# A change to a kernel

A Trainium2 kernel in raw Bass. Each change is traced through the code before it is run; then its result is given, and at the end why.

## The inputs

From the reference program:

~~~python
D_MODEL = 1024
BATCH = 1
SEQ = 1024
DEPTH = 1
N_MEM = 256
GDN_HEADS = 4
GDN_HEAD_DIM = 128
GDN_CONV = 4
GDN_CHUNK = 64
SWA_HEADS = 8
SWA_HEAD_DIM = 64
DILATED_BRANCHES = ((128, 1), (512, 4), (2048, 16))
SWA_BLOCK = 128
MEM_HEADS = 4
MEM_HEAD_DIM = D_MODEL // MEM_HEADS
D_FF = 2816
EPS = 1e-6
GDN_W = GDN_HEADS * GDN_HEAD_DIM
SWA_W = SWA_HEADS * SWA_HEAD_DIM
MIX_W = GDN_W + SWA_W
IN_SIZES = (GDN_W, GDN_W, GDN_W, GDN_W, GDN_HEADS, GDN_HEADS, SWA_W, SWA_W, SWA_W)
IN_COLS = sum(IN_SIZES)
IN_SPLITS = tuple(int(c) for c in np.cumsum(IN_SIZES)[:-1])
kernel_name = "hybrid_gdn_dilated_alibi_macaron_sandwich"
_drawn_inputs = setup_inputs
def setup_inputs(seed: int = 0) -> dict:
    key = jax.random.key(seed)
    ks = iter(jax.random.split(key, 40))
    nrm = lambda shape, fan_in: jax.random.normal(next(ks), shape, jnp.float32) * (fan_in ** -0.5)
    gain = lambda n: 1.0 + 0.05 * jax.random.normal(next(ks), (DEPTH, n), jnp.float32)
    x = jax.random.normal(next(ks), (BATCH, SEQ, D_MODEL), jnp.float32)
    mem = jax.random.normal(next(ks), (BATCH, N_MEM, D_MODEL), jnp.float32)
    a_log = jnp.log(jax.random.uniform(next(ks), (DEPTH, GDN_HEADS), jnp.float32, 1.0, 16.0))
    dt = jnp.exp(jax.random.uniform(next(ks), (DEPTH, GDN_HEADS), jnp.float32,
                                    np.log(1e-3), np.log(1e-1)))
    dt_bias = dt + jnp.log(-jnp.expm1(-dt))
    return {
        "x": x,
        "mem": mem,
        "ffn1_pre_g": gain(D_MODEL),
        "ffn1_w_gate": nrm((DEPTH, D_MODEL, D_FF), D_MODEL),
        "ffn1_w_up": nrm((DEPTH, D_MODEL, D_FF), D_MODEL),
        "ffn1_w_down": nrm((DEPTH, D_FF, D_MODEL), D_FF),
        "ffn1_post_g": gain(D_MODEL),
        "mix_pre_g": gain(D_MODEL),
        "w_in": nrm((DEPTH, D_MODEL, IN_COLS), D_MODEL),
        "gdn_conv_w": nrm((DEPTH, GDN_CONV, 3 * GDN_W), GDN_CONV),
        "gdn_a_log": a_log,
        "gdn_dt_bias": dt_bias,
        "gdn_norm_g": gain(GDN_HEAD_DIM),
        "w_out": nrm((DEPTH, MIX_W, D_MODEL), MIX_W),
        "mix_post_g": gain(D_MODEL),
        "mem_pre_g": gain(D_MODEL),
        "mem_kv_g": gain(D_MODEL),
        "mem_wq": nrm((DEPTH, D_MODEL, D_MODEL), D_MODEL),
        "mem_wk": nrm((DEPTH, D_MODEL, D_MODEL), D_MODEL),
        "mem_wv": nrm((DEPTH, D_MODEL, D_MODEL), D_MODEL),
        "mem_wo": nrm((DEPTH, D_MODEL, D_MODEL), D_MODEL),
        "mem_post_g": gain(D_MODEL),
        "ffn2_pre_g": gain(D_MODEL),
        "ffn2_w_gate": nrm((DEPTH, D_MODEL, D_FF), D_MODEL),
        "ffn2_w_up": nrm((DEPTH, D_MODEL, D_FF), D_MODEL),
        "ffn2_w_down": nrm((DEPTH, D_FF, D_MODEL), D_FF),
        "ffn2_post_g": gain(D_MODEL),
    }
def setup_inputs(seed=0):
    import zlib
    import numpy as np
    out = dict(_drawn_inputs(seed))
    spreads = {}
    factors = {'ffn2_pre_g': 2.937, 'ffn2_post_g': 4.208}
    for name, (base, spread) in spreads.items():
        noise = np.random.default_rng([zlib.crc32(name.encode()), seed]).standard_normal(out[name].shape)
        drawn = base * np.exp(spread * noise) if base else spread * noise
        out[name] = __import__('jax').numpy.asarray(drawn.astype(out[name].dtype))
    for name, factor in factors.items():
        out[name] = (out[name] * factor).astype(out[name].dtype)
    return out
~~~

## The kernel

This version passes the check below. Parts that the changes do not touch are left out, as marked.

~~~python
from contextlib import ExitStack
import math
import concourse.bass as bass
from concourse import mybir
F32 = mybir.dt.float32
F32R = mybir.dt.float32r
I32 = mybir.dt.int32
ACT = mybir.ActivationFunctionType
ALU = mybir.AluOpType
AXX = mybir.AxisListType.X
P = 128
D = 1024
S = 1024
NMEM = 256
KT = D // P
TOK = 512
HALVES = S // TOK
TT = TOK // P
# ... lines 19 to 32 left out
NBANK = 4
# ... lines 34 to 131 left out
def hybrid_layer(nc, t):
    ctx = ExitStack()
    with ctx:
# ... lines 135 to 144 left out
        def sem(name):
            return ctx.enter_context(nc.semaphore(name))
# ... lines 147 to 149 left out
        XB = 18432
# ... lines 151 to 157 left out
        AR = CZ + 32 * K
        cursor[0] = AR + 32 * K
        xbuf = at("xbuf", [P, TT, D], XB)
# ... lines 161 to 168 left out
        w_raw = at("w_raw", [P, RING, D], WR)
        w_hi = at("w_hi", [P, RING, D], WH, F32R)
        w_lo = at("w_lo", [P, RING, D], WL, F32R)
# ... lines 172 to 178 left out
        res_hc = at("res_hc", [P, TT, D], HC)
        oT = at("oT", [P, TT, D], OT)
        res_cz = at("res_cz", [P, TT, D], CZ)
        memx = at("memx", [P, TT, D], CZ)
        km_made = at("km_made", [P, KT, NMEM], OT)
        vm_made = (at("vm_made_hi", [P, 2, D], OT + 8 * K, F32R), at("vm_made_lo", [P, 2, D], CZ + 8 * K, F32R))
# ... lines 185 to 194 left out
        fg_end = at("fg_end", [P, TT, D], AR)
        grow_z = at("grow_z", [P, D], CZ + 16 * K)
        junk_z = at("junk_z", [P, D], CZ + 20 * K)
        grow_a = at("grow_a", [P, D], AR + 20 * K)
        junk_a = at("junk_a", [P, D], AR + 24 * K)
        grow_c = at("grow_c", [P, D], HC)
        junk_c = at("junk_c", [P, D], HC + 4 * K)
        ident = small("ident", [P, P])
        ones = small("ones", [P, P])
        tri_u = small("tri_u", [P, P])
        m_lvl = small("m_lvl", [P, 1 + len(LEVELS), P])
        state = small("state", [P, GH, GD])
        g_pre = small("g_pre", [P, 5, KT])
        conv_w = small("conv_w", [P, 12, 4])
        carry = small("carry", [P, 12, 3])
        ngain = small("ngain", [P, 1])
        dt_row = small("dt_row", [P, GH])
        neg_a = small("neg_a", [P, GH])
        ssq_pre = small("ssq_pre", [P, 34])
        rs_pre = small("rs_pre", [P, 34])
        ssq_post = small("ssq_post", [P, 32])
        rs_post = small("rs_post", [P, 32])
        ssq_end = small("ssq_end", [P, 8])
        half_pow = small("half_pow", [P, 8])
        own = small("own", [P, 2, 2, TT, 2, 2])
        oth = small("oth", [P, 2, 2, TT, 2, 2])
        A = [ctx.enter_context(nc.psum_tensor(f"acc{b}", [P, 512], F32)) for b in range(NBANK)]
        SB = [ctx.enter_context(nc.psum_tensor(f"side{b}", [P, 512], F32)) for b in range(4)]
        def scratch(name, shape, dt=F32):
            return nc.dram_tensor(name, shape, dt, kind="Internal").ap()
        x_dram = scratch("x_dram", (S, D))
        q_dram = scratch("q_dram", (HALVES, 2, 4, P, TOK), F32R)
        k_dram = scratch("k_dram", (HALVES, 2, 4, P, TOK), F32R)
        v_dram = scratch("v_dram", (HALVES, TT, P, AH * AD))
        km_dram = scratch("km_dram", (P, KT, NMEM))
        vm_dram = scratch("vm_dram", (2, P, 2, D), F32R)
        bias_dram = scratch("bias_dram", (AH, P, BW))
        stat_dram = scratch("stat_dram", (AH // 2, 2, TOK, 4))
        RES = (oT, oT, res_hc, oT, res_cz, res_cz, oT, res_cz)
        R_OF_Q = {3: 0, 4: 1, 5: 2, 6: 3, 7: 4, 8: 5}
        HALF_OF_R = (0, 1, 0, 0, 1, 1, 0, 1)
        XN = (memx, xbuf, xbuf, oT, oT, oT, oT, res_cz, res_cz)
        OPER = (ha, hb, ha, hb, ha, hc, ha, hb, hb)
# ... lines 238 to 244 stand in the diff
            nt = PRE_TILES[q] if q is not None else TT
            steps = []
            for s in range(nt + (3 if r is not None and q is not None else 1)):
                steps += [s] + [REST] * (BETWEEN.get(q, 0) if 1 <= s <= 3 else 0)
            return steps + [REST] * SLACK.get(q, 0)
        def norm_ticks(r, q):
            return len(norm_steps(r, q))
        gain_in = [sem("gain_in_mem"), sem("gain_in_ffn1")]
        const_in = sem("const_in")
        mem_in = [sem(f"mem_in{k}") for k in range(2)]
# ... lines 255 to 260 stand in the diff
        w_landed = [sem(f"w_landed{k}") for k in range(RING)]
        w_hi_ok = sem("w_hi_ok")
        w_lo_ok = sem("w_lo_ok")
        pe_done = sem("pe_done")
        acc_act = sem("acc_act")
        acc_dve = sem("acc_dve")
        act_hi_ok = sem("act_hi_ok")
        act_lo_ok = sem("act_lo_ok")
        dve_seq = sem("dve_seq")
        pre_ssq = sem("pre_ssq")
        pre_v = sem("pre_v")
        pre_rs = sem("pre_rs")
        pre_xn = sem("pre_xn")
        pre_tr = sem("pre_tr")
        pre_hi = sem("pre_hi")
        pre_lo = sem("pre_lo")
        post_ssq = sem("post_ssq")
        post_v = sem("post_v")
        post_rs = sem("post_rs")
        post_x = sem("post_x")
        end_ssq = sem("end_ssq")
        end_fg = sem("end_fg")
        end_sum = sem("end_sum")
        conv_ok = sem("conv_ok")
        conv_silu = sem("conv_silu")
        z_ok = sem("z_ok")
        qk_hi_ok = sem("qk_hi_ok")
        slot_stored = [sem(f"slot_stored{k}") for k in range(4)]
        kv_made = sem("kv_made")
        vm_hi_ok = sem("vm_hi_ok")
        mem_kv_in = sem("mem_kv_in")
        km_in = [sem("km_in0"), sem("km_in1")]
        vm_in = sem("vm_in")
        bias_made = sem("bias_made")
        bias_stored = [sem("bias_stored0"), sem("bias_stored1")]
        delta = {n: sem("d_" + n) for n in (
            "ab_psum", "ab_sbuf", "ab_exp", "g_ready", "g_sums", "g_spread", "g_exp",
# ... lines 298 to 364 left out
        def out_cols(n, a=0):
            return slice(256 * (n % 2) + a * AD, 256 * (n % 2) + (a + 1) * AD)
# ... lines 367 to 381 left out
        def _(sp):
# ... lines 383 to 400 left out
            def cols(w, base, n):
                for j in range(n):
                    load(cview, wcols(w, base + j * P))
            def gdn_in():
                cols(t["w_in"], 0, 12)
                load(lambda b, i: cview(b, i)[:, :, 0:8], wcols(t["w_in"], AB0, 8))
            def z_in():
                cols(t["w_in"], 12 * P, GH)
            def qk_in():
                cols(t["w_in"], QB0, 6)
            def kv_in():
                cols(t["w_in"], QB0 + 6 * P, 2)
# ... lines 413 to 418 left out
            for k in range(TT):
                sp.dma_start(xbuf[:, k, :], t["x"][0][k * P:(k + 1) * P, :]).then_inc(x_first[k], 16)
# ... lines 421 to 438 left out
            cols(t["mem_wq"], 0, KT)
# ... lines 440 to 448 left out
            cols(t["mem_wq"], 0, KT)
# ... lines 450 to 459 left out
        def _(pool):
            job = [None]
            def tick(n=1):
                for _ in range(n):
                    if job[0] is not None:
                        next(job[0], None)
            def finish():
                if job[0] is not None:
# ... lines 468 to 499 left out
            def x_load(src, h):
                for k in range(TT):
                    rows = slice((h * TT + k) * P, (h * TT + k + 1) * P)
                    pool.dma_start(xbuf[:, k, :], src[rows, :]).then_inc(x_in[k], 16)
            def roots(ssq, rs, n, own, done):
                pool.tensor_scalar(rs[:, n:n + 1], ssq[:, n:n + 1], 1.0 / D, EPS, ALU.mult, ALU.add).then_inc(own, 1)
                pool.wait_ge(own, n + 1)
                pool.tensor_tensor(rs[:, n:n + 1], rs[:, n:n + 1], half_pow[:, 0:1], ALU.pow).then_inc(done, 1)
            def norm(r, q):
                nt = PRE_TILES[q] if q is not None else TT
                off = 2 if r is not None else 0
                for s in norm_steps(r, q):
                    if r is not None:
                        if s == 0:
                            pool.dma_start(GROW[r][:], t[POST_GAIN[r]][0].partition_broadcast(P)).then_inc(grow_in, 16)
                        if s < nt:
                            pool.wait_ge(post_ssq, r * TT + s + 1)
                            roots(ssq_post, rs_post, r * TT + s, post_v, post_rs)
                        if 1 <= s <= nt:
                            k = s - 1
                            pool.wait_ge(post_x, r * TT + k + 1)
                            dst = x_dram if r < 6 else t["out"][0]
                            hrow = (HALF_OF_R[r] * TT + k) * P
                            pool.dma_start(dst[hrow:hrow + P, :], xbuf[:, k, :]).then_inc(x_stored[k], 16)
                    if q is not None and off <= s < nt + off:
# ... lines 525 to 528 left out
                if q is not None:
                    for k in range(KT // 2):
                        yield
            def x_next(src, h, r, q):
                pool.wait_ge(pre_xn, PRE_BASE[q] + PRE_TILES[q])
                if r is not None:
                    for k in range(TT):
                        pool.wait_ge(x_stored[k], 16 * (r + 1))
# ... lines 537 to 546 left out
            def biases():
                pool.wait_ge(attn["log_count"], TT)
                for hd in range(AH):
# ... lines 550 to 557 left out
                    pool.tensor_scalar(b, b, 8.0 * 2.0 ** -(hd + 1), 0.0, ALU.mult, ALU.add).then_inc(bias_made, 1)
                    pool.wait_ge(bias_made, 4 * hd + 3)
                    pool.tensor_tensor(b, b, lc[:, 3, :], ALU.add).then_inc(bias_made, 1)
# ... lines 561 to 594 left out
            def qk_load(h, hd):
                s = attn["qk_in0"] if hd % 2 == 0 else attn["qk_in1"]
                p, ch = hd // 2, slice((hd % 2) * AD, (hd % 2 + 1) * AD)
                for a in range(2):
                    rows = slice(a * AD, (a + 1) * AD)
# ... lines 600 to 603 left out
                for b in range(2):
                    for a in range(2):
                        rows = slice(a * AD, (a + 1) * AD)
# ... lines 607 to 635 left out
            def mixer(h):
# ... lines 637 to 643 left out
                for what, l, k in MIXER[h]:
                    n = h * TT + l
                    if what == "chunk":
                        cs = slice(l * 4, l * 4 + 4)
                        if k == 0:
                            pool.wait_ge(delta["sumsq"], 2 * n + 2)
                            pool.tensor_scalar(sm[:, 12, 4:8], sm[:, 10, 4:8], 1.0, EPS, ALU.mult, ALU.add).then_inc(delta["meansq"], 1)
# ... lines 651 to 662 left out
                        elif k == 3:
                            pool.wait_ge(delta["kS_qS"], n + 1)
                            pool.tensor_tensor(state[:], state[:], bc_h(sm[:, 5, cs]), ALU.mult).then_inc(delta["state_decayed"], 1)
# ... lines 666 to 674 left out
                    elif what == "load" and l == 0:
# ... lines 676 to 680 left out
                        if h:
                            pool.wait_ge(pre_xn, PRE_BASE[6] + TT)
                            for k2 in range(TT):
                                pool.wait_ge(x_stored[k2], 16 * 4)
# ... lines 685 to 757 left out
            for k in range(TT):
                pool.wait_ge(x_stored[k], 16 * 3)
# ... lines 760 to 766 left out
            pool.wait_ge(memo["out_lo"], 8)
            x_load(x_dram, 0)
            job[0] = mix_job
            tick(2 * sum(O0_SUB))
            pool.wait_ge(pe_done, DONE[START["kv1"] - 1])
            job[0] = norm(3, 6)
            for n in range(6):
                if n in (1, 2):
                    qkv_store(1, 5 + n)
                tick(2)
            for n in range(8, 12):
                qkv_store(1, n)
            finish()
            job[0] = mix_job
            finish()
            pool.wait_ge(attn["scores"], 2 * UNITS)
            x_next(x_dram, 1, 3, 6)
            pool.wait_ge(delta["mix_lo"], 4)
            for _ in norm(4, 7):
                pass
            pool.wait_ge(pre_tr, 8 * KT)
            pool.dma_start(km_all[:], km_dram).then_inc(mem_kv_in, 16)
            for k in range(TT):
                pool.wait_ge(x_stored[k], 16 * 5)
            for hd in range(MH):
                vm_load(1, hd)
            pool.wait_ge(memo["out_lo"], 16)
            x_load(x_dram, 1)
            for _ in norm(5, 8):
                pass
            x_next(x_dram, 0, 5, 8)
            pool.wait_ge(pre_tr, 9 * KT)
            for _ in norm(6, None):
                pass
            for k in range(TT):
                pool.wait_ge(x_stored[k], 16 * 7)
            x_load(x_dram, 1)
# ... lines 804 to 810 stand in the diff
                pool.tensor_scalar(ssq_post[:, n:n + 1], ssq_end[:, k:k + 1], 1.0, 4.0 * EPS, ALU.mult, ALU.add).then_inc(end_sum, 1)
            for k in range(TT):
                n = 7 * TT + k
                pool.wait_ge(end_ssq, TT + k + 1)
                pool.wait_ge(end_sum, TT)
                pool.tensor_tensor(rs_post[:, n:n + 1], ssq_end[:, TT + k:TT + k + 1], ssq_post[:, n:n + 1], ALU.add).then_inc(post_v, 1)
                pool.wait_ge(post_v, n + 1)
                pool.tensor_tensor(rs_post[:, n:n + 1], rs_post[:, n:n + 1], half_pow[:, 0:1], ALU.pow).then_inc(post_rs, 1)
                if k:
                    end_store(k - 1)
# ... lines 821 to 826 stand in the diff
            blk = [0]
            job = [None]
            def tick():
                if job[0] is not None:
                    next(job[0], None)
            def finish():
                if job[0] is not None:
                    for _ in job[0]:
                        pass
                job[0] = None
            def chain(*jobs):
                for j in jobs:
                    yield from j
            def bank_free(n):
                if n >= NBANK:
                    e, c = EV[n - NBANK]
                    pe.wait_ge(acc_act if e == "a" else acc_dve, c)
            def emptied(n):
                pe.wait_ge(acc_act, EVC[n][0])
                pe.wait_ge(acc_dve, EVC[n][1])
            def cgran_ab(op, sub):
                i = g[0]
                g[0] += 1
                xh, xl = op
                both_parts = cview(w_hi, i)
                pe.wait_ge(w_lo_ok, i + 1)
                bank_free(BANK[i])
                out = A[BANK[i] % NBANK]
                for k in range(KT):
                    pe.matmul(out[0:16, :], both_parts[:, k, 0:16], xh[:, k, :], start=(k == 0), stop=False)
                    done = pe.matmul(out[0:8, :], both_parts[:, k, 0:8], xl[:, k, :], start=False, stop=(k == KT - 1))
                    if k == KT - 1:
# ... lines 859 to 864 stand in the diff
                xh, xl = op
                hi, lo = cview(w_hi, i), cview(w_lo, i)
# ... lines 867 to 873 stand in the diff
                    if k == KT - 1:
                        done.then_inc(pe_done, 1)
                    if k in KCUT[sub]:
                        tick()
            def rgroup(op, n, tiles, subs, act0=None):
                xh, xl = op
                for j in range(n):
                    sub = subs[j] if isinstance(subs, tuple) else subs
                    i = g[0]
                    g[0] += 1
                    hi, lo = rview(w_hi, i), rview(w_lo, i)
                    pe.wait_ge(w_lo_ok, i + 1)
                    if act0 is not None:
                        pe.wait_ge(act_lo_ok, act0 + 2 * j + 2)
                    for tt in range(tiles):
                        if j == 0:
                            bank_free(BANK[i] + tt)
                        out = A[(BANK[i] + tt) % NBANK][:]
                        ts = slice(tt * P, (tt + 1) * P)
                        for k in range(2):
                            kk = 2 * j + k
                            pe.matmul(out, xh[:, kk, ts], hi[:, k, :], start=(kk == 0), stop=False)
                            pe.matmul(out, xl[:, kk, ts], hi[:, k, :], start=False, stop=False)
                            done = pe.matmul(out, xh[:, kk, ts], lo[:, k, :], start=False, stop=(kk == 2 * n - 1))
                        if j == n - 1 or tt == tiles - 1:
                            done.then_inc(pe_done, 1)
                        if any(c and c[-1] == tt for c in CUTS[tiles, sub]):
                            tick()
                    if any(not c for c in CUTS[tiles, sub]):
                        tick()
            def up(op, nb, sub):
                for _ in range(2 * nb):
                    cgran(op, sub)
                blk[0] += nb
            def dn(c, sub):
                for _ in range(2):
                    rgroup((act_hi, act_lo), CH[c] // 2, TT, sub, blk[0] - CH[c])
            def gdn_in(op, sub):
                for _ in range(12):
                    cgran(op, sub)
                cgran_ab(op, sub)
            def z_in(op, sub):
                for _ in range(GH):
                    cgran(op, sub)
            def qk_in(op, sub):
                for _ in range(6):
                    cgran(op, sub)
            def kv_in(op, sub):
                for _ in range(2):
# ... lines 923 to 929 stand in the diff
                if q is None:
                    return
                nt = PRE_TILES[q]
                for k in range(KT):
                    if k == 0:
                        pe.wait_ge(pre_xn, PRE_BASE[q] + nt)
                        if q == 6:
                            pe.wait_ge(delta["out_sbuf"], TT + 2)
                    elif k >= len(PRE_BANKS[q]):
                        pe.wait_ge(pre_lo, q * KT + k - 3)
                    for tt in range(nt):
                        tr = pe.transpose(PRE_BANKS[q][k % len(PRE_BANKS[q])][:, tt * P:(tt + 1) * P],
                                          XN[q][:, tt, k * P:(k + 1) * P], ident[:])
                    tr.then_inc(pre_tr, 1)
                    if k % 2:
                        yield
            def bias_job():
                for _ in range(BIAS_TICKS):
                    yield
            def mixer(h):
                def tok(n, l, b):
                    for hd in range(GH):
                        tr = pe.transpose(SB[b][:, hd * P:(hd + 1) * P], chunk_of(l, b)[:, hd, :], ident[:])
                    tr.then_inc(delta["tok_major"], 1)
                def output_tr(n, l):
                    pe.wait_ge(delta["out_normed"], n + 1)
                    for hd in range(GH):
                        tr = pe.transpose(SB[3][:, hd * P:(hd + 1) * P], chunk_of(l, 2)[:, hd, :], ident[:])
                    tr.then_inc(delta["outT_psum"], 1)
                def chunk(l, k):
                    n = h * TT + l
                    v, s = (k - LEVEL0) // 2, 2 ** ((k - LEVEL0) // 2 + 1) if k >= LEVEL0 else 0
                    if k == 0:
                        if l:
                            pe.wait_ge(delta["out_sbuf"], n)
                        else:
                            pe.wait_ge(delta["g_exp"], 2 * h + 1)
# ... lines 967 to 972 left out
                    elif k == 1:
# ... lines 974 to 976 left out
                        for hd in range(GH):
                            hs = slice(hd * P, (hd + 1) * P)
# ... lines 979 to 981 left out
                    elif k == 2:
# ... lines 983 to 987 left out
                        for hd in range(GH):
                            hs = slice(hd * P, (hd + 1) * P)
# ... lines 990 to 992 left out
                    elif k == 3:
                        pe.wait_ge(delta["T_first"], n + 1)
                        for hd in range(GH):
                            hs = slice(hd * P, (hd + 1) * P)
                            tr = pe.transpose(SB[0][:, hs], arena[:, T_, hs], ident[:])
                        tr.then_inc(delta["U_psum"], 1)
                    elif k < LEVEL0 + 12 and (k - LEVEL0) % 2 == 0:
# ... lines 1000 to 1005 left out
                        for hd in range(GH):
                            hs = slice(hd * P, (hd + 1) * P)
                            c0, c1 = slice(hd * P, hd * P + s), slice(hd * P + s, (hd + 1) * P)
# ... lines 1009 to 1014 left out
                        if v:
                            if v == 1:
                                pe.wait_ge(delta["out_decayed"], n + 1)
                            for hd in range(GH):
                                hs = slice(hd * P, (hd + 1) * P)
                                if s == P // 2:
                                    c0 = slice(hd * P, hd * P + s)
# ... lines 1022 to 1025 left out
                    elif k < LEVEL0 + 12:
# ... lines 1027 to 1032 left out
                        for hd in range(GH):
                            hs = slice(hd * P, (hd + 1) * P)
                            c0, c1 = slice(hd * P, hd * P + s), slice(hd * P + s, (hd + 1) * P)
# ... lines 1036 to 1044 left out
                    elif k == LEVEL0 + 12:
                        pe.wait_ge(delta["U_level"], 6 * n + 6)
                        for hd in range(GH):
                            hs = slice(hd * P, (hd + 1) * P)
                            mm = pe.matmul(SB[1][:, hs], arena[:, U_, hs], arena[:, R_, hs], start=True, stop=True)
                        mm.then_inc(delta["vnew_psum"], 1)
                    else:
# ... lines 1052 to 1055 left out
                        for hd in range(GH):
                            hs = slice(hd * P, (hd + 1) * P)
# ... lines 1058 to 1060 left out
                def qk(u):
# ... lines 1062 to 1070 left out
                    tile = slice(i * P, (i + 1) * P)
# ... lines 1072 to 1095 left out
                def pv(u):
# ... lines 1097 to 1099 left out
                    ch = slice((hd % 2) * AD, (hd % 2 + 1) * AD)
# ... lines 1101 to 1295 left out
            for tt in range(TT):
                bank_free(BANK[i] + tt)
                out = A[(BANK[i] + tt) % NBANK][:]
                ts = slice(tt * P, (tt + 1) * P)
# ... lines 1300 to 1308 left out
        def _(act):
# ... lines 1310 to 1314 left out
            def tick():
                if job[0] is not None:
                    next(job[0], None)
            def finish():
                if job[0] is not None:
# ... lines 1320 to 1357 left out
            def copy_out(n, val, dst, cols=TOK):
                if EV[n][0] == "a":
                    act.wait_ge(pe_done, val)
                    act.activation(dst, A[n % NBANK][:, 0:cols], ACT.Copy).then_inc(acc_act, 1)
            def cplain(n, sub, dst_of, cols=TOK, before=None):
                subs = sub if isinstance(sub, tuple) else (sub,) * n
                for j in range(n):
                    i = section(subs[j])
                    def out(i=i, j=j):
                        if before and EV[BANK[i]][0] == "a":
                            before(j)
                        copy_out(BANK[i], DONE[i], dst_of(j), cols)
                    pend[0] = out
            def rgroup(n, tiles, subs, dst_of, before=None, high=None):
                for j in range(n):
# ... lines 1373 to 1378 left out
                    def some(s, i=i, cut=cut):
                        for tt in cut[s]:
                            if before and EV[BANK[i] + tt][0] == "a":
                                before(tt)
                            if high:
                                act.wait_ge(pe_done, TILE0[i] + tt + 1)
                                act.activation(dst_of(tt), A[(BANK[i] + tt) % NBANK][:], ACT.Copy).then_inc(high, 1)
# ... lines 1386 to 1392 left out
            def up(j0, j1, sub):
                for j in range(j0, j1):
# ... lines 1395 to 1397 left out
                    def gate(i=i, b=b):
# ... lines 1399 to 1401 left out
                        act.activation(sg[:, b % 2, :], A[BANK[i] % NBANK][:], ACT.Silu).then_inc(acc_act, 1)
# ... lines 1403 to 1415 left out
            def gdn_in(h, sub):
                for j in range(12):
                    i = section(sub)
                    n = h * 12 + j
                    def raw(i=i, j=j, n=n):
# ... lines 1421 to 1423 left out
                        act.activation(raw_of(h, j)[:, 3:3 + TOK], A[BANK[i] % NBANK][:], ACT.Copy).then_inc(acc_act, 1)
# ... lines 1425 to 1430 left out
                def ab(i=i):
# ... lines 1432 to 1434 left out
                    act.activation(ab_of(h), A[BANK[i] % NBANK][0:16, :], ACT.Copy).then_inc(acc_act, 1)
                pend[0] = ab
            def z_in(sub):
                for j in range(GH):
                    i = section(sub)
                    def z(i=i, j=j):
                        act.wait_ge(pe_done, DONE[i])
                        act.activation(zT[:, j, :], A[BANK[i] % NBANK][:], ACT.Silu).then_inc(acc_act, 1)
                    pend[0] = z
            def qk_blocks(h, n0, n1, sub):
                for n in range(n0, n1):
                    i = section(sub)
                    def hi(i=i, n=n):
                        act.wait_ge(pe_done, DONE[i])
                        slot_free(act, h, 2 * (n % 2), n // 2)
                        act.activation(qk_slot(h, n, 0), A[BANK[i] % NBANK][:], ACT.Copy).then_inc(qk_hi_ok, 1)
# ... lines 1451 to 1456 left out
            def norm(r, q):
                nt = PRE_TILES[q] if q is not None else TT
                off = 2 if r is not None else 0
                h = HALF_OF_R[r] if r is not None else None
                for s in norm_steps(r, q):
                    if r is not None and s < nt:
# ... lines 1463 to 1468 left out
                        if q is not None and s > off:
# ... lines 1470 to 1472 left out
                    if q is not None and off <= s < nt + off:
# ... lines 1474 to 1479 left out
                        elif r is None:
                            act.wait_ge(x_in[k], 16 * x_turn(r, q))
                        else:
                            act.wait_ge(post_x, r * TT + k + 1)
                        if n:
                            act.wait_ge(pre_ssq, n)
                        if r is not None:
                            act.wait_ge(post_ssq, r * TT + min(s + 1, nt))
                        src = memx if q == 0 else xbuf
# ... lines 1489 to 1491 left out
                if q is None:
                    return
                w = nt * P
                for k in range(KT):
                    act.wait_ge(pre_tr, q * KT + k + 1)
                    act.activation(OPER[q][0][:, k, 0:w], PRE_BANKS[q][k % len(PRE_BANKS[q])][:, 0:w], ACT.Copy,
# ... lines 1498 to 1681 left out
            flush()
            finish()
            job[0] = mix_job
            ffn(0, 2, 3, oT, 3)
            finish()
            rows_to(res_cz, 4, 2)
            flush()
            job[0] = norm(4, 7)
            up(0, 4, 2)
            finish()
            cplain(KT, 2, lambda j: qm[1][:, j, :])
            flush()
            job[0] = memory(1)
            up(4, 6, 2)
            dn(2, 2, oT)
            finish()
            rows_to(res_cz, 4, 2)
            flush()
            job[0] = norm(5, 8)
            up(0, CH[3], 2)
            dn(3, 2, oT)
            finish()
            flush()
            job[0] = norm(6, None)
            ffn(0, 3, 2, res_cz)
            up(0, CH[3], 2)
            finish()
            rows_to(res_cz, 2, 2, halves=(0,))
            flush()
            turn0 = BANK[g[0]]
            g[0] += 2
            for ch in range(2):
                for k in range(TT):
                    act.wait_ge(acc_dve, EV[turn0 + (ch - 1) * TT + k][1])
                    act.wait_ge(post_ssq, 7 * TT)
                    if ch or k:
                        act.wait_ge(end_ssq, ch * TT + k)
# ... lines 1719 to 1724 stand in the diff
            blk = [0]
            job = [None]
            pend = [None, None]
            n_seq = [0]
            turn_of = {}
            def link(ins):
                n_seq[0] += 1
                ins.then_inc(dve_seq, 1)
                dve.wait_ge(dve_seq, n_seq[0])
            def tick():
                if job[0] is not None:
                    next(job[0], None)
            def finish():
                if job[0] is not None:
                    for _ in job[0]:
                        pass
                job[0] = None
            def chain(*jobs):
                for j in jobs:
                    yield from j
            def split(j):
                if j >= NG:
                    return
                dve.wait_ge(w_hi_ok, j + 1)
                if j in (START["gdn0"] + 12, START["gdn1"] + 12):
                    dve.tensor_tensor(cview(w_hi, j)[:, :, 8:16], cview(w_raw, j)[:, :, 0:8],
                                      cview(w_hi, j)[:, :, 0:8].bitcast(F32), ALU.subtract).then_inc(w_lo_ok, 1)
                else:
                    dve.tensor_tensor(w_lo[:, j % RING, :], w_raw[:, j % RING, :], w_hi[:, j % RING, :].bitcast(F32),
                                      ALU.subtract).then_inc(w_lo_ok, 1)
            def flush():
                first, second = pend
                pend[0] = pend[1] = None
                if first:
                    first()
                if second:
                    second()
# ... lines 1762 to 1776 left out
            def copy_out(n, val, dst, cols=TOK):
                if EV[n][0] == "d":
                    dve.wait_ge(pe_done, val)
                    dve.tensor_copy(dst, A[n % NBANK][:, 0:cols]).then_inc(acc_dve, 1)
            def cplain(n, sub, dst_of, cols=TOK, before=None):
                subs = sub if isinstance(sub, tuple) else (sub,) * n
                for j in range(n):
                    i = section(subs[j])
                    def out(i=i, j=j):
                        if before and EV[BANK[i]][0] == "d":
                            before(j)
                        copy_out(BANK[i], DONE[i], dst_of(j), cols)
# ... lines 1789 to 1805 left out
            def up(j0, j1, sub):
                for j in range(j0, j1):
# ... lines 1808 to 1811 left out
                    def mul(i=i, gi=gi, b=b):
# ... lines 1813 to 1816 left out
                        dve.tensor_tensor(prod[:, b % 2, :], A[BANK[i] % NBANK][:], sg[:, b % 2, :], ALU.mult).then_inc(acc_dve, 1)
# ... lines 1818 to 1823 left out
            def dn(c, sub, res, halves=(0, 1)):
                for ch in halves:
                    def put(tt, turn, val, ch=ch):
# ... lines 1827 to 1829 left out
                        else:
# ... lines 1831 to 1833 left out
                            dve.tensor_tensor(dst, A[turn % NBANK][:], dst, ALU.add).then_inc(acc_dve, 1)
# ... lines 1835 to 1840 left out
            def gdn_in(h, sub):
                for j in range(12):
                    i = section(sub)
                    n = h * 12 + j
                    def conv(i=i, j=j, n=n):
# ... lines 1846 to 1854 left out
                        for tap in (1, 2, 3):
                            ins = dve.scalar_tensor_tensor(out=y, in0=raw[:, tap:tap + TOK], scalar=conv_w[:, j, tap:tap + 1],
                                                           in1=y, op0=ALU.mult, op1=ALU.add)
# ... lines 1858 to 1869 left out
            def qk_blocks(h, n0, n1, sub):
                for n in range(n0, n1):
                    i = section(sub)
                    def lo(i=i, n=n):
                        dve.wait_ge(qk_hi_ok, 8 * h + n + 1)
                        slot_free(dve, h, 2 * (n % 2) + 1, n // 2)
                        dve.tensor_tensor(qk_slot(h, n, 1), A[BANK[i] % NBANK][:], qk_slot(h, n, 0).bitcast(F32),
# ... lines 1877 to 1887 left out
            def norm(r, q):
                nt = PRE_TILES[q] if q is not None else TT
                off = 2 if r is not None else 0
                for s in norm_steps(r, q):
                    if r is not None and 1 <= s <= nt:
# ... lines 1893 to 1899 left out
                        link(dve.scalar_tensor_tensor(out=f, in0=f, scalar=rs_post[:, n:n + 1], in1=GROW[r][:],
                                                      op0=ALU.mult, op1=ALU.mult))
                        dve.scalar_tensor_tensor(out=xbuf[:, k, :], in0=f, scalar=POST_C[r], in1=xbuf[:, k, :],
                                                 op0=ALU.mult, op1=ALU.add).then_inc(post_x, 1)
                    if q is not None and off < s <= nt + off:
# ... lines 1905 to 1907 left out
                        if r is not None:
                            dve.wait_ge(post_x, r * TT + k + 1)
                        src = memx if q == 0 else xbuf
                        dve.tensor_scalar(XN[q][:, k, :], src[:, k, :], rs_pre[:, n:n + 1], None, ALU.mult).then_inc(pre_xn, 1)
                    yield
                if q is None:
                    return
                w = nt * P
                for k in range(KT):
                    dve.wait_ge(pre_hi, q * KT + k + 1)
                    dve.scalar_tensor_tensor(out=OPER[q][1][:, k, 0:w], in0=PRE_BANKS[q][k % len(PRE_BANKS[q])][:, 0:w],
                                             scalar=g_pre[:, PRE_GAIN[q], k:k + 1],
                                             in1=OPER[q][0][:, k, 0:w].bitcast(F32),
                                             op0=ALU.mult, op1=ALU.subtract).then_inc(pre_lo, 1)
                    if k % 2:
                        yield
            def bias_job():
# ... lines 1925 to 1935 left out
                link(dve.tensor_tensor(m4, m4, m16, ALU.add))
                yield
                link(dve.scalar_tensor_tensor(out=m4, in0=di, scalar=128.0, in1=m4, op0=ALU.is_le, op1=ALU.add))
# ... lines 1939 to 1943 left out
                link(dve.tensor_tensor(lm, lm, m16, ALU.add))
# ... lines 1945 to 1947 left out
                link(dve.tensor_tensor(lm, lm, m4, ALU.add))
# ... lines 1949 to 1951 left out
            def mixer(h):
# ... lines 1953 to 1964 left out
                def out_sum(n, l):
                    dve.wait_ge(delta["out_squares"], n + 1)
                    link(dve.tensor_reduce(sm[:, 14, 4:8], chunk_of(l, 1), AXX, ALU.add))
                    dve.scalar_tensor_tensor(out=sm[:, 14, 0:4], in0=sm[:, 14, 4:8], scalar=1.0 / GD,
                                             in1=sm[:, 12, 8 + 4 * (n % 2):12 + 4 * (n % 2)],
                                             op0=ALU.mult, op1=ALU.add).then_inc(delta["out_meansq"], 1)
# ... lines 1971 to 1976 left out
                def chunk(l, k):
                    n = h * TT + l
                    cs = slice(l * 4, l * 4 + 4)
                    v, s = (k - LEVEL0) // 2, 2 ** ((k - LEVEL0) // 2 + 1) if k >= LEVEL0 else 0
                    if k == 0:
                        ex = arena[:, QK_, :]
                        dve.wait_ge(delta["squares"], 2 * n + 1)
                        dve.tensor_reduce(sm[:, 10, 0:4], hv(DECAY), AXX, ALU.add).then_inc(delta["sumsq"], 1)
                        dve.wait_ge(delta["tok_major"], 4 * n + 4)
                        dve.tensor_tensor(hv(QK_), sv(3), bc_h(sm[:, 7, cs]), ALU.subtract).then_inc(delta["g_taken"], 1)
# ... lines 1987 to 1990 left out
                        dve.tensor_reduce(sm[:, 10, 4:8], hv(A_), AXX, ALU.add).then_inc(delta["sumsq"], 1)
                        dve.tensor_tensor(hv(KD), sv(1), bc_h(sm[:, 6, cs]), ALU.mult).then_inc(delta["k_decayed"], 1)
                        dve.wait_ge(delta["sumsq"], 2 * n + 1)
                        link(dve.tensor_scalar(sm[:, 12, 8 + 4 * (n % 2):12 + 4 * (n % 2)], sm[:, 10, 0:4],
                                               EPS * GD, EPS * EPS * GD, ALU.mult, ALU.add))
                    elif k == 1:
                        dve.wait_ge(delta["roots"], n + 1)
                        dve.tensor_tensor(sm[:, 11, 0:4], be[:, cs], sm[:, 13, 4:8], ALU.mult).then_inc(delta["row_scale"], 1)
# ... lines 1999 to 2002 left out
                        link(dve.tensor_tensor(sm[:, 11, 8:12], sm[:, 11, 4:8], sm[:, 4, cs], ALU.mult))
# ... lines 2004 to 2013 left out
                    elif k == 3:
# ... lines 2015 to 2017 left out
                        dve.tensor_tensor(chunk_of(l, 0), sv(2), bc_h(sm[:, 4, cs]), ALU.mult).then_inc(delta["out_decayed"], 1)
# ... lines 2019 to 2037 left out
                    elif k == LEVEL0 + 13:
# ... lines 2039 to 2041 left out
                        dve.tensor_tensor(state[:], state[:], sv(0), ALU.add).then_inc(delta["state_ready"], 1)
                        dve.tensor_tensor(chunk_of(l, 0), chunk_of(l, 0), sv(2), ALU.add).then_inc(delta["out_sbuf"], 1)
                def smax(u):
# ... lines 2045 to 2053 left out
                    for a in range(h + 1):
                        m = LB if h else (i + 1) * P
                        b0 = a * LB if h else TOK - m
                        ins = dve.tensor_tensor_reduce(prob_of(n)[:, a * LB:a * LB + m], SB[n % 2][:, a * LB:a * LB + m],
                                                       bias_of(hd)[:, b0:b0 + m], 1.0, NEG, ALU.add, ALU.max, mx[:, a:a + 1])
# ... lines 2059 to 2064 left out
                def fin(u):
                    n = h * UNITS + u
                    hd, i = u // TT, u % TT
                    ch = slice((hd % 2) * AD, (hd % 2 + 1) * AD)
# ... lines 2069 to 2078 left out
                def merge(p, k):
# ... lines 2080 to 2087 left out
                    elif k == 1:
# ... lines 2089 to 2091 left out
                        link(dve.tensor_tensor(mn, mn, e_oth, ALU.add))
# ... lines 2093 to 2097 left out
                    elif k == 3:
# ... lines 2099 to 2101 left out
                        dve.tensor_tensor(dst, SB[2][:].rearrange("p (r c) -> p r c", r=TT), dst, ALU.add).then_inc(attn["outT_sum"], 1)
                for what, l, k in MIXER[h]:
                    if what == "ab" and l == 0:
                        dve.wait_ge(delta["ab_sbuf"], h + 1)
                        link(dve.tensor_tensor(ab, SB[0][:, 0:64].rearrange("p (l e) -> p l e", e=16)[:, :, 8:16], ab, ALU.add))
                        link(dve.tensor_tensor(c4(xx), ab[:, :, 0:GH], dtb, ALU.add))
                        link(dve.tensor_scalar(c4(eb), ab[:, :, GH:2 * GH], -1.0, 80.0, ALU.mult, ALU.min))
                        dve.scalar_tensor_tensor(out=u_, in0=xx, scalar=-1.0, in1=xx, op0=ALU.mult, op1=ALU.min).then_inc(delta["ab_exp"], 1)
                    elif what == "ab" and l == 1:
                        dve.wait_ge(delta["ab_exp"], 2 * h + 2)
                        link(dve.tensor_scalar(eb, eb, 1.0, None, ALU.add))
                        link(dve.reciprocal(be, eb))
                        link(dve.tensor_scalar(q_, u_, 2.0, None, ALU.add))
# ... lines 2115 to 2118 left out
                        for odd in (13, 11, 9, 7, 5, 3):
                            link(dve.scalar_tensor_tensor(out=q_, in0=q_, scalar=1.0 / odd, in1=z2, op0=ALU.add, op1=ALU.mult))
                        link(dve.scalar_tensor_tensor(out=q_, in0=q_, scalar=1.0, in1=z_, op0=ALU.add, op1=ALU.mult))
                        link(dve.tensor_scalar(xx, xx, 0.0, None, ALU.max))
                        link(dve.scalar_tensor_tensor(out=q_, in0=q_, scalar=2.0, in1=xx, op0=ALU.mult, op1=ALU.add))
# ... lines 2124 to 2157 left out
            def memory(h):
# ... lines 2159 to 2173 left out
                for u in range(18):
                    if u < 16:
# ... lines 2176 to 2180 left out
                        cols = slice((u % TT) * P, (u % TT + 1) * P)
                        dve.wait_ge(memo["pT_hi"], n + 1)
                        dve.tensor_tensor(mpt_low[h][:, (u // TT) % 2, :, cols], B[2][:, 0:NMEM].rearrange("p (c q) -> p c q", c=2),
                                          mpt[:, (u // TT) % 2, :, cols].bitcast(F32), ALU.subtract).then_inc(memo["pT_sbuf"], 1)
# ... lines 2185 to 2204 left out
            def vm_put(tt, turn, val, ch):
                n_vm[0] += 1
                cs = slice(ch * TOK, (ch + 1) * TOK)
                dve.wait_ge(vm_hi_ok, n_vm[0])
                dve.tensor_tensor(vm_made[1][:, tt, cs], A[turn % NBANK][:], vm_made[0][:, tt, cs].bitcast(F32),
# ... lines 2210 to 2262 left out
            ffn(0, 2, 3, oT, 3)
            finish()
            rows_to(res_cz, 4, 2)
            flush()
            job[0] = norm(4, 7)
            up(0, 4, 2)
            finish()
            cplain(KT, 2, lambda j: qm[1][:, j, :])
            flush()
            job[0] = memory(1)
            up(4, 6, 2)
            dn(2, 2, oT)
            finish()
            rows_to(res_cz, 4, 2)
            flush()
            job[0] = norm(5, 8)
            up(0, CH[3], 2)
            dn(3, 2, oT)
            finish()
            flush()
            job[0] = norm(6, None)
            ffn(0, 3, 2, res_cz)
            up(0, CH[3], 2)
            finish()
            dn(3, 2, res_cz, halves=(0,))
            flush()
            turn0 = BANK[g[0]]
            tile0 = TILE0[g[0] + 1]
            g[0] += 2
            dve.wait_ge(grow_in, 16 * 8)
            def scaled(k, ch):
                cs = slice(ch * TOK, (ch + 1) * TOK)
                dve.wait_ge(acc_dve, EV[turn0 + (ch - 1) * TT + k][1])
                dve.tensor_tensor(fg_end[:, k, cs], res_cz[:, k, cs], GROW[7][:, cs], ALU.mult).then_inc(end_fg, 1)
            def new_x(k):
                n = 7 * TT + k
# ... lines 2299 to 2306 stand in the diff
                dst = res_cz[:, k, TOK:]
                dve.wait_ge(acc_dve, EV[turn_of[1, k]][1])
                dve.wait_ge(pe_done, tile0 + k + 1)
                dve.tensor_tensor(dst, A[(turn0 + k) % NBANK][:], dst, ALU.add).then_inc(acc_dve, 1)
                scaled(k, 1)
                if k:
                    new_x(k - 1)
            new_x(TT - 1)
            assert g[0] == NG
_INS = ["x", "mem", "ffn1_pre_g", "ffn1_w_gate", "ffn1_w_up", "ffn1_w_down", "ffn1_post_g",
        "mix_pre_g", "w_in", "gdn_conv_w", "gdn_a_log", "gdn_dt_bias", "gdn_norm_g", "w_out", "mix_post_g",
        "mem_pre_g", "mem_kv_g", "mem_wq", "mem_wk", "mem_wv", "mem_wo", "mem_post_g",
        "ffn2_pre_g", "ffn2_w_gate", "ffn2_w_up", "ffn2_w_down", "ffn2_post_g"]
def kernel(**inputs):
    import numpy as np
    import concourse.bacc as bacc
    from concourse.bass_utils import run_bass_kernel_spmd
    nc = bacc.Bacc("TRN2", target_bir_lowering=False, num_devices=1)
    arrays, aps = {}, {}
    for name in _INS:
        a = np.ascontiguousarray(inputs[name])
        arrays["in_" + name] = a
        aps[name] = nc.dram_tensor("in_" + name, a.shape, mybir.dt.from_np(a.dtype), kind="ExternalInput").ap()
    aps["out"] = nc.dram_tensor("out_x", (1, S, D), F32, kind="ExternalOutput").ap()
    with nc.allow_non_contiguous_dma(reason="small gains, channels onto partitions"):
        hybrid_layer(nc, aps)
    got = run_bass_kernel_spmd(nc, [arrays], core_ids=[0])
    return got.results[0]["out_x"]
~~~

## The check

Each version is built for the chip and then run in the instruction-level simulator with its race detector on. The run must end, and the outputs must be finite and agree with the reference within bounds. A version can fail by a data race, a semaphore race, a deadlock, NaN or inf, wrong values, a read of memory that it has not written, or a refusal by the build. The simulator fills memory that was never written with NaN and refuses most reads of bytes that still belong to an earlier tile.

## Change 1, to the kernel above

~~~diff
--- before.py
+++ after.py
@@ -238,7 +238,7 @@
         GROW = (grow_z, grow_z, grow_a, grow_c, grow_z, grow_z, grow_z, grow_z)
         JUNK_POST = (junk_z, junk_z, junk_a, junk_c, junk_z, junk_z, junk_z, junk_z)
         JUNK_PRE = (junk_z, junk_z, junk_z, junk_z, junk_z, junk_a, junk_c, junk_z, junk_z)
-        PRE_BANKS = [SB + A] + [SB] * 8
+        PRE_BANKS = [A[0:1] + SB + A[1:]] + [SB] * 8
         def x_turn(r, q):
             return r + 2 if r is not None else q - 1
         def norm_steps(r, q):
@@ -255,6 +255,7 @@
         x_first = [sem(f"x_first{k}") for k in range(TT)]
         x_in = [sem(f"x_in{k}") for k in range(TT)]
         x_stored = [sem(f"x_stored{k}") for k in range(TT)]
+        last_stored = sem("last_stored")
         grow_in = sem("grow_in")
         mask_st = sem("mask_st")
         neg_rdy = sem("neg_rdy")
@@ -804,7 +805,8 @@
             pool.dma_start(GROW[7][:], t[POST_GAIN[7]][0].partition_broadcast(P)).then_inc(grow_in, 16)
             def end_store(k):
                 pool.wait_ge(post_x, 7 * TT + k + 1)
-                pool.dma_start(t["out"][0][(TT + k) * P:(TT + k + 1) * P, :], xbuf[:, k, :]).then_inc(x_stored[k], 16)
+                cols = slice(0, D if k < TT - 1 else TOK)
+                pool.dma_start(t["out"][0][(TT + k) * P:(TT + k + 1) * P, cols], xbuf[:, k, cols]).then_inc(x_stored[k], 16)
             for k in range(TT):
                 n = 7 * TT + k
                 pool.wait_ge(end_ssq, k + 1)
@@ -821,6 +823,7 @@
             end_store(TT - 1)
             for k in range(TT):
                 pool.wait_ge(x_stored[k], 16 * 8)
+            pool.wait_ge(last_stored, 16)
         @block.tensor
         def _(pe):
             g = [0]
@@ -859,6 +862,7 @@
                         done.then_inc(pe_done, 1)
                     if k in KCUT[sub]:
                         tick()
+            fresh = [None]
             def cgran(op, sub, n=TOK, m=P):
                 i = g[0]
                 g[0] += 1
@@ -867,7 +871,10 @@
                 pe.wait_ge(w_lo_ok, i + 1)
                 bank_free(BANK[i])
                 out = A[BANK[i] % NBANK][0:m, 0:n]
+                q, fresh[0] = fresh[0], None
                 for k in range(KT):
+                    if q is not None:
+                        pe.wait_ge(pre_lo, q * KT + k + 1)
                     pe.matmul(out, hi[:, k, 0:m], xh[:, k, 0:n], start=(k == 0), stop=False)
                     pe.matmul(out, hi[:, k, 0:m], xl[:, k, 0:n], start=False, stop=False)
                     done = pe.matmul(out, lo[:, k, 0:m], xh[:, k, 0:n], start=False, stop=(k == KT - 1))
@@ -923,7 +930,10 @@
                     cgran(op, sub)
                 rgroup(op, 4, TT, sub)
             def ready(q):
-                pe.wait_ge(pre_lo, (q + 1) * KT)
+                if q == 6:
+                    pe.wait_ge(pre_lo, (q + 1) * KT)
+                else:
+                    fresh[0] = q
             def norm(r, q):
                 for _ in range(norm_ticks(r, q)):
                     yield
@@ -1719,6 +1729,8 @@
                     act.activation(junk_z[:, 0:TOK], res_cz[:, k, ch * TOK:(ch + 1) * TOK], ACT.Square, scale=(4.0 / D) ** 0.5,
                                    accum_out=ssq_end[:, ch * TT + k:ch * TT + k + 1]).then_inc(end_ssq, 1)
             assert g[0] == NG
+            act.wait_ge(post_x, 8 * TT + 1)
+            act.dma_start(t["out"][0][(2 * TT - 1) * P:2 * TT * P, TOK:], xbuf[:, TT - 1, TOK:]).then_inc(last_stored, 16)
         @block.vector
         def _(dve):
             g = [0]
@@ -2299,8 +2311,9 @@
                 dve.wait_ge(x_in[k], 16 * x_turn(7, None))
                 dve.wait_ge(end_fg, TT + k + 1)
                 dve.wait_ge(post_rs, n + 1)
-                dve.scalar_tensor_tensor(out=xbuf[:, k, :], in0=fg_end[:, k, :], scalar=rs_post[:, n:n + 1], in1=xbuf[:, k, :],
-                                         op0=ALU.mult, op1=ALU.add).then_inc(post_x, 1)
+                for cs in (slice(0, D),) if k < TT - 1 else (slice(0, TOK), slice(TOK, D)):
+                    dve.scalar_tensor_tensor(out=xbuf[:, k, cs], in0=fg_end[:, k, cs], scalar=rs_post[:, n:n + 1],
+                                             in1=xbuf[:, k, cs], op0=ALU.mult, op1=ALU.add).then_inc(post_x, 1)
             for k in range(TT):
                 scaled(k, 0)
             for k in range(TT):
~~~

### Trace

1. The hunks in order.
 - `PRE_BANKS[0]` becomes A0, SB0, SB1, SB2, SB3, A1, A2, A3 (it was SB0 to SB3, then A0 to A3). Still eight banks.
 - A new semaphore, `last_stored`.
 - `end_store(k)` stores only columns 0 to 511 when k is 3.
 - Pool also waits `last_stored` at 16.
 - `fresh = [None]`, and `cgran` takes a q from it and waits `pre_lo` per k.
 - `ready(q)` keeps the full wait only for q 6; otherwise it sets `fresh[0]`.
 - ACT waits `post_x` at 33 and stores columns 512 to 1023 of the last row tile.
 - `new_x(3)` becomes two DVE instructions, each incrementing `post_x`.

2. The bank list, q = 0. PE transposes use `PRE_BANKS[q][k % len(PRE_BANKS[q])]`; eight entries and KT = 8 mean each bank is used once. k = 0 goes to A0, k = 1 to 4 to SB0 to SB3, k = 5 to 7 to A1 to A3. The branch `elif k >= len(PRE_BANKS[q])` is never taken for q 0. ACT's hi copy and DVE's lo subtraction index the same list, so all three engines agree on the bank.

3. Who next writes A0 to A3? `bank_free(n)` has `if n >= NBANK`, so the first four turns wait for nothing. Before, `ready(0)` waited `pre_lo` at 8 for all banks; that wait is gone. Can the first granule overwrite undrained data? With bank turn 0 it writes A0. At k = 0 it waits `pre_lo` at 0*8+0+1 = 1. DVE raises that after `dve.wait_ge(pre_hi, q * KT + k + 1)`, so both readers of A0's transpose have finished. The matmul at k = 0 has `start=True`, and the transposes in A0 are data already consumed.

4. The second granule goes to A1, where k = 5 was transposed. PE is in order, and the first granule has by then passed k = 7 with `pre_lo` at 8, so A1, A2 and A3 are drained. With the old list, A0 held k = 4, and the relaxed wait at k = 0 would have been a bank conflict; the reordering removes that. Two engines on one bank and quadrant at once is an error in the Trainium skill's PSUM page; here, during the first granule, PE writes only A0 while ACT and DVE drain the others.

5. The operand reads. In the first granule, k reads `xh[:, k]` and `xl[:, k]`. hi of k is written by ACT under `pre_hi`, lo of k by DVE under `pre_lo`, and lo waits for hi. `pre_lo >= q*8+k+1` therefore covers both. Example, q = 3: k = 0 waits 25, k = 4 waits 29, k = 7 waits 32, the old `(q + 1) * KT`. `pre_lo` rises only on DVE, in order, so each value names one slice. Later granules follow on PE after the wait for k = 7.

6. Is `fresh` always consumed by a `cgran`? `up`, `gdn_in` and the query product (`cplain(KT, 2, ...)` on ACT and DVE) begin with column granules. The PE call sites of `ready` are in lines left out; a call followed directly by `rgroup` or `cgran_ab` would leave its operand unguarded. For q 7 and q 8 the printed ACT and DVE sequences show column granules next. For q 0 the order of memory K and V is not visible.

7. Can the new waits hang? `pre_lo` for k 4 to 7 of q needs transposes of those k, which the PE job emits. If `ready(q)` comes after `finish()`, as the ACT and DVE sequences show for q 7 and 8, they are all issued. The old wait at the same point demanded all eight already, so anything that hung now would have hung then.

8. What else did the full wait guard? `tick()` inside the first granule can now run a job while ACT and DVE still drain SB0 to SB3. If that job writes SB, it conflicts. Suppose the job is `norm(r, q+1)`: its first transpose waits `pre_xn` at `PRE_BASE[q+1] + nt`. DVE increments that by instructions issued after the eight lo instructions of q, and DVE is strict FIFO by the Trainium skill's PSUM page; those lo instructions waited for ACT's hi reads. So SB is drained.

9. Jobs of other kinds. After q 8, DVE and ACT show `job[0] = norm(6, None)`, and PE's `norm` with q None only yields. After q 7, `finish()` leaves no job during the query granules and `memory(1)` starts afterwards. After q 6 the resumed `mix_job` could touch SB at once, since its waits may already be met; that q keeps the full wait `pe.wait_ge(pre_lo, (q + 1) * KT)`.

10. q 4 and q 5 are among those that remain. If `mixer(0)` starts in the first granule of q 4, its earliest SB write could depend only on an older copy. The chunk part waits `g_exp` at 1, which sits behind DVE's `ab` arithmetic and so, where that job follows the norm, behind the lo instructions. The PE side of the `ab` step and the job assignment are left out. This is an open risk, not a finding.

11. The tail on DVE. For k = 0, 1, 2 the tuple has one slice 0 to 1023 and `post_x` reaches 29, 30, 31. For k = 3 the slices are 0 to 511 (32) and 512 to 1023 (33). Each reads `fg_end` and `xbuf` in the same columns, with no overlap between the two. `rs_post[:, n:n+1]` is guarded by `dve.wait_ge(post_rs, n + 1)`, and `end_fg` at TT + k + 1 = 8 covers both halves. Shapes are [128, 512] in SBUF with a [128, 1] scalar, as legal as before.

12. The stores. Pool's `end_store(3)` waits 28 + 3 + 1 = 32 and reads columns 0 to 511: exactly what the first half wrote. Does it race with DVE's second half? That writes columns 512 to 1023, disjoint. ACT waits `8 * TT + 1` = 33 and reads columns 512 to 1023, rows 896 to 1023 of `out`. Pool's store for k = 3 begins at row (4+3)*128 = 896, so the two cover the tile without overlap. `TT - 1` is the slot in both.

13. Semaphore ends. Can another DVE instruction raise `post_x` to 33? The count runs 4 per r, 32 in all, plus the extra one; no earlier r has a split. `x_stored[3]` still gets one +16 for r 7, so the wait at 128 holds. `last_stored` has a single +16 from ACT's DMA and one wait at 16. The DMA is issued from ACT, a legal HWDGE issuer, and is plain, with neither cast nor transpose. No later ACT work is delayed.

14. Weighing. The tail is closed by counts 32 and 33. The riskiest new access is the first granule's write to A0 before the other banks are drained; `pe.wait_ge(pre_lo, q * KT + k + 1)` together with A0 holding k = 0 closes it. What remains is a bank conflict on SB through a mixer tick around q 4 or 5, or an unguarded first `rgroup`, neither supported by printed lines. The forecast is that the version passes.

Verdict before the run: it passes the check (chance of passing: 77 in 100).

### Result

The version passed the check. It also gave the right result on a Trainium2 chip.

## Why change 1 passed

A near version failed with a data race:

~~~text
PsumBankConflict: PSUM bank conflict (core 0): Activation READ(acc0) and the earlier PE WRITE(acc0) both use PSUM bank 0, partitions 0-31, and nothing orders them: the earlier instruction is PE instruction #19 and engine Activation is only synchronized with PE instructions through #10.
Prior Instruction I-2043 :  PE Matmult out=[dt.float32@acc0_set:[[512, 128], [1, 256]]] in=[dt.float32r@ha_hi_64_set:[[4096, 128], [1, 256]], dt.float32r@w_lo_63_set:[[3072, 128], [1, 128]]] start_tensor_calc=False stop_tensor_calc=False tile_size=(128, 128) tile_position=(0, 0) 
[cut]
~~~

From that version to this one:

~~~diff
--- before.py
+++ after.py
@@ -239,5 +239,5 @@
         JUNK_POST = (junk_z, junk_z, junk_a, junk_c, junk_z, junk_z, junk_z, junk_z)
         JUNK_PRE = (junk_z, junk_z, junk_z, junk_z, junk_z, junk_a, junk_c, junk_z, junk_z)
-        PRE_BANKS = [SB + A] + [SB] * 8
+        PRE_BANKS = [A[0:1] + SB + A[1:]] + [SB] * 8
         def x_turn(r, q):
             return r + 2 if r is not None else q - 1
@@ -256,4 +256,5 @@
         x_in = [sem(f"x_in{k}") for k in range(TT)]
         x_stored = [sem(f"x_stored{k}") for k in range(TT)]
+        last_stored = sem("last_stored")
         grow_in = sem("grow_in")
         mask_st = sem("mask_st")
@@ -822,5 +823,6 @@
             end_store(TT - 1)
             for k in range(TT):
-                pool.wait_ge(x_stored[k], 16 * (8 + (k == TT - 1)))
+                pool.wait_ge(x_stored[k], 16 * 8)
+            pool.wait_ge(last_stored, 16)
         @block.tensor
         def _(pe):
@@ -929,5 +931,8 @@
                 rgroup(op, 4, TT, sub)
             def ready(q):
-                fresh[0] = q
+                if q == 6:
+                    pe.wait_ge(pre_lo, (q + 1) * KT)
+                else:
+                    fresh[0] = q
             def norm(r, q):
                 for _ in range(norm_ticks(r, q)):
@@ -1726,5 +1731,5 @@
             assert g[0] == NG
             act.wait_ge(post_x, 8 * TT + 1)
-            act.dma_start(t["out"][0][(2 * TT - 1) * P:2 * TT * P, TOK:], xbuf[:, TT - 1, TOK:]).then_inc(x_stored[TT - 1], 16)
+            act.dma_start(t["out"][0][(2 * TT - 1) * P:2 * TT * P, TOK:], xbuf[:, TT - 1, TOK:]).then_inc(last_stored, 16)
         @block.vector
         def _(dve):
~~~

The weak point is the relaxed wait in `cgran`. For its first k, PE waits only `pre_lo` at `q * KT + k + 1`, so the first granule writes its A bank while ACT and DVE may still be draining the transposes of the later k. For q = 0 the transpose banks include A0 to A3, and the first granule's own bank is A0. `PRE_BANKS = [A[0:1] + SB + A[1:]]` keeps this right: A0 holds the k = 0 transpose, whose two readers are done once `pre_lo` is 1. A1 to A3 hold k = 5 to 7, and PE has waited for `pre_lo` 8 before the next granule.

The near version had `SB + A`, so A0 held k = 4. Its first granule could write A0 at `pre_lo` 1, before ACT's hi read of k = 4. The message says this: Activation READ(acc0) against PE WRITE(acc0), nothing ordering them. The printed PE write is a matmul of 256 columns with the low weights, consistent with the first memory granule, likely q = 0. The rule, one bank and quadrant for one engine at a time, comes from the PSUM page and the message.

The near version also lacked the full wait for q 6 and shared `x_stored[TT - 1]` between two queues; its run stopped before showing either.

The trace in hindsight. The forecast was right. Steps 3 and 4 decided it: A0 with k = 0, A1 to A3 drained by `pre_lo` 8, and step 4 named the old list's conflict in A0, which the near run shows. Recounted: 33 for the last `post_x`, row 896, 32 for q = 3 at k = 7, all correct. Steps 6 and 10 rested on left-out call sites and job assignments of PE; the pass settles for the simulator that no unguarded operand or SB conflict arises there, and the chip run gave the right result. Step 9's reason for q 6, that the resumed `mix_job` could touch SB, is plausible but its failure is not run.

To carry over. When one full wait is split into a wait per slice, list every PSUM bank the full wait also protected, and if the first bank written next is one of them, check that it is the one whose slice the first small wait covers.
